# A change to a kernel

A Trainium2 kernel in raw Bass. Each change is traced through the code before it is run; then its result is given, and at the end why.

## The inputs

From the reference program:

~~~python
D_MODEL = 2048
BATCH = 1
SEQ = 256
DEPTH = 2
PLE_DIM = 256
EPS = 1e-6
RW_HEAD_DIM = 64
RW_WIDTH = D_MODEL // 4
RW_HEADS = RW_WIDTH // RW_HEAD_DIM
RW_DECAY_RANK = 32
RW_AAA_RANK = 32
RW_GATE_RANK = 96
RW_LN_EPS = 64e-5
RW_COLS = 3 * RW_WIDTH + RW_DECAY_RANK + RW_AAA_RANK + RW_GATE_RANK
GD_HEAD_DIM = 128
GD_WIDTH = 3 * D_MODEL // 8
GD_HEADS = GD_WIDTH // GD_HEAD_DIM
GD_CONV = 5
GD_CHUNK = 64
GD_COLS = 4 * GD_WIDTH + 4 * GD_HEADS
ML_V_DIM = 128
ML_QK_DIM = 64
ML_WIDTH = D_MODEL - RW_WIDTH - GD_WIDTH
ML_HEADS = ML_WIDTH // ML_V_DIM
ML_CHUNK = 64
ML_GATE_CAP = 15.0
ML_COLS = 2 * ML_HEADS * ML_QK_DIM + 2 * ML_WIDTH + 4 * ML_HEADS
N_IN = RW_COLS + GD_COLS + ML_COLS
D_FF = 11 * D_MODEL // 4
FFN_CONV = 3
kernel_name = "hybrid_rwkv7_gdn_mlstm_encoder"
~~~

The reference program's inputs, by name, type and shape:

~~~text
x: float32 [1, 256, 2048]
p: float32 [2, 1, 256, 256]
norm_mix: float32 [2, 2048]
w_in: float32 [2, 2048, 7120]
rw_shift_mu: float32 [2, 2, 1696]
rw_w0: float32 [2, 2, 512]
rw_w2: float32 [2, 2, 32, 512]
rw_a0: float32 [2, 2, 512]
rw_a2: float32 [2, 2, 32, 512]
rw_g2: float32 [2, 96, 512]
rw_k_k: float32 [2, 512]
rw_k_a: float32 [2, 512]
rw_r_k: float32 [2, 8, 64]
rw_ln_g: float32 [2, 512]
rw_ln_b: float32 [2, 512]
gd_conv_w: float32 [2, 5, 2304]
gd_a_log: float32 [2, 2, 6]
gd_dt_bias: float32 [2, 2, 6]
gd_norm_g: float32 [2, 128]
ml_i_bias: float32 [2, 2, 6]
ml_f_bias: float32 [2, 2, 6]
ml_norm_g: float32 [2, 768]
w_out: float32 [2, 2048, 2048]
norm_ffn: float32 [2, 2048]
w_up: float32 [2, 2048, 11264]
ffn_conv_w: float32 [2, 3, 11264]
ffn_conv_b: float32 [2, 11264]
w_down: float32 [2, 5632, 2048]
norm_ple: float32 [2, 2048]
w_ple_gate: float32 [2, 2048, 2048]
w_ple_proj: float32 [2, 256, 2048]
norm_final: float32 [2048]
~~~

## The kernel

This version passes the check below. Parts that the changes do not touch are left out, as marked.

~~~python
from contextlib import ExitStack
import math
import concourse.bass as bass
from concourse import mybir
from concourse.bass import ds
F32 = mybir.dt.float32
F32R = mybir.dt.float32r
BF16 = mybir.dt.bfloat16
I16 = mybir.dt.int16
ALU = mybir.AluOpType
ACT = mybir.ActivationFunctionType
AX_X = mybir.AxisListType.X
# ... lines 13 to 17 left out
def trunk(nc, x, p, norm_mix, w_in, rw_shift_mu, rw_w0, rw_w2, rw_a0, rw_a2, rw_g2, rw_k_k, rw_k_a,
# ... lines 19 to 22 left out
    T = x.shape[1]
# ... lines 24 to 32 left out
    GP, MP = GH // 2, MH // 2
# ... lines 34 to 85 left out
    with ExitStack() as ctx:
# ... lines 87 to 119 left out
        LEVELS, HB = 6, P // 2
        lev = [sb(f"lev{d}", [P, LEVELS, HB], BF16) for d in range(2)]
        pred = [sb(f"pred{d}", [P, 2, P], BF16) for d in range(2)]
        centre = sb("centre", [P, P])
        one_h = sb("one_h", [P, P], BF16)
# ... lines 125 to 147 left out
        scores = [sb("scores0", [P, 4, 4, P]), at("scores1", [P, 4, 4, P], sc1_place)]
# ... lines 149 to 183 left out
        w2sb = scores[0][0:2 * RD, 0:2, :, :].rearrange("p a b c -> p (a b c)").rearrange("p (d c) -> p d c", d=2)
        g2sb = scores[0][0:RG, 3, :, :].rearrange("p b c -> p (b c)")
# ... lines 186 to 201 left out
        ufg = [scores[d][:, 0, 2:4, :] for d in range(2)]
        S0g = [scores[d][:, 0, 0:2, :] for d in range(2)]
        pT = XS[0][:, :, :].rearrange("p a c -> p (a c)").rearrange("p (k t) -> p k t", t=T)
        ps = [ctx.enter_context(nc.psum_tensor(f"ps{i}", [P, 512], F32)) for i in range(8)]
        NAMES = """consts masks h_in rows_in mixp_in pin_in proj_in nf_in mixp_free w2_in mln_in
            landed0 landed1 landed2 landed3 hi_ready lo_ready slot_done par_turned par_ready h_ready h_chunk rms_ready rstd_ready rep_psum rep_ready ut_psum ut_hi ut_ready
            blk_low blk_evac blk_centre blk_taps lora_act lora_psum lora_ready gate_psum gate_ready
            rw_sq rw_ssq rw_rn rw_vt rw_vtc rw_cs rw_exp rw_cf rw_coef rw_sqd rw_ops rw_nt rw_sc rw_scc rw_masked rw_pv rw_rf
# ... lines 210 to 218 left out
        S = {n: sem(n) for n in NAMES}
# ... lines 220 to 222 left out
        LEV = LEVELS
        SMALL = 4
        assert LEV == SMALL + 2 and 1 << (SMALL + 1) == 32
        EARLY = HALVES = (slice(0, HB), slice(HB, P))
# ... lines 227 to 267 left out
        def ml_flat(d):
            return scores[d][:, :, :, :].rearrange("p a b c -> p (a b c)")[:, 0:4 * T]\
                .rearrange("p (h j t) -> p h j t", h=2, j=2)
        def ml_diag(d):
            flat = scores[d][:, :, :, :].rearrange("p a b c -> p (a b c)")
# ... lines 273 to 358 left out
        def _(pool):
# ... lines 360 to 362 left out
            for dst, v in ((ones[:], 1.0), (one_h[:], 1.0), (ident[:], 0.0), (headones[:], 0.0), (prow, 0.0),
# ... lines 364 to 379 left out
            for d in range(2):
                step, cm = ((1, -1), (-1, 1))[d]
                for j in range(2):
                    sel(pred[d][:, j, :], one_h[:], ALU.is_gt, 0, [[step, P]], cm)
            pool.drain()
            for m in range(LEVELS):
                b = 1 << m
                for d in range(2):
                    cols = lev_full[d][:, m, :].rearrange("p (n w) -> p n w", w=2 * b)
                    early, late = (cols[:, :, 0:b], cols[:, :, b:2 * b])[::1 - 2 * d]
                    one3 = one_h[:, :].rearrange("p (n w) -> p n w", w=2 * b)[:, :, 0:b]
# ... lines 391 to 398 left out
            for d in range(2):
                for half in HALVES:
                    pool.tensor_copy(lev[d][half, :, :], lev_full[d][half, :, half])
            pool.drain().then_inc(S["masks"], 1)
            with pool.Fori(0, DEPTH) as L:
# ... lines 404 to 424 left out
                def rw_masks(c, output):
                    n8 = pool.snap(L * (8 * RC) + 8 * c)
                    for d in range(2):
                        step, cm = ((1, -1), (-1, 1))[d]
                        pool.wait_ge(S["rw_scc"], n8 + ((5 if output else 3) + d))
                        pool.tensor_tensor(pst[:, 0:1], ident[:, 0:1], ident[:, 0:1], ALU.mult)
                        if output:
                            sel(scores[d][:, 3, :, :], scores[d][:, 3, :, :], ALU.is_ge, 0, [[0, 4], [step, P]], cm)
                        else:
                            sel(scores[d][:, 0:2, :, :], scores[d][:, 0:2, :, :], ALU.is_ge, -1, [[1, 2], [0, 4], [step, P]], cm)
# ... lines 435 to 481 left out
                for i in range(GP):
# ... lines 483 to 488 left out
                        pool.wait_ge(S["gd_arg"], pool.snap(n * 2) + 1)
                        split_lo(sg, SL_OUT + 1)
                    for j in range(2):
                        for d in range(2):
                            step, cm = ((1, -1), (-1, 1))[d]
                            pool.wait_ge(S["gd_d"], pool.snap(n * 2) + (2 * d + j + 1))
                            pool.tensor_tensor(pst[:, 0:1], ident[:, 0:1], ident[:, 0:1], ALU.mult)
                            sel(scores[d][:, j, :, :], scores[d][:, j, :, :], ALU.is_ge, j - 1, [[0, 4], [step, P]], cm)
                            pool.drain().then_inc(S["gd_dm"], 1)
                    pool.wait_ge(S["inv_tn1"], pool.snap(L * (2 * (RC + GP)) + (i * 2 + 2 * RC)) + 2)
                    if i:
                        add_partial(ng, -2)
                        split_lo(sg, SL_OUT + 2)
                    split_lo(sg, SL_OUT + 3)
                    if i:
                        add_partial(ng, -1)
                    split_lo(sg, SL_OUT + 4)
                    add_partial(ng, 0)
                    split_lo(sg, SL_OUT + 5)
                    for d in range(2):
                        step, cm = ((1, -1), (-1, 1))[d]
                        pool.wait_ge(S["ml_d"], n + (d + 1))
                        pool.tensor_tensor(pst[:, 0:1], ident[:, 0:1], ident[:, 0:1], ALU.mult)
                        dg = ml_diag(d)
                        for h in range(2):
                            sel(dg[h], dg[h], ALU.is_ge, 0, [[0, 2], [step, P]], cm)
                        pool.drain().then_inc(S["ml_dm"], 1)
                    split_lo(sg, SL_OUT + 6)
                    split_lo(sg, SL_OUT + 7)
                    add_partial(ng, 1)
                pool.wait_ge(S["yt_ready"], L * 8 + (2 * GP + 2))
                add_partial(ng, 2)
                add_partial(ng, 3)
                with pool.Fori(0, NU) as i:
                    pool.wait_ge(S["up_vconv"], L * NU + (i + 2))
                    pool.tensor_tensor(up_buf(0), up_buf(0), up_buf(1), ALU.mult)
                    pool.drain()
                    pool.tensor_copy(ghi[:, ds(i * 4, 4), :], up_buf(0))
                    pool.drain()
                    pool.tensor_tensor(glo[:, ds(i * 4, 4), :], up_buf(0), ghi[:, ds(i * 4, 4), :].bitcast(F32),
                                       ALU.subtract).then_inc(S["up_done"], 1)
        @block.tensor
        def _(pe):
            pe.sem_inc(S["slot_done"], RING)
            pe.sem_inc(S["lo_ready"], RING)
            pe.sem_inc(S["wo_added"], 2)
            for credit in ("mixp_free", "up_gsum", "up_vsum", "up_gconv", "up_vconv", "up_done"):
                pe.sem_inc(S[credit], 1)
            pe.wait_ge(S["consts"], 1)
            def mm(o_, a, b, start, stop):
                return pe.matmul(o_, a, b, start=start, stop=stop, skip_group_check=True)
            def turn(o_, a):
                n = a.shape[0]
                return pe.transpose(o_, a, ident[0:n, 0:n])
            def slot_wait(base, slot):
                pe.wait_ge(S["lo_ready"], base + (RING + slot + 1))
            def product(o_, a, b, first, last):
                mm(o_, a[0], b[0], first, False)
                mm(o_, a[0], b[1], False, False)
                return mm(o_, a[1], b[0], False, last)
            def wparts(slot, kk, lo, n):
                return tuple(w[:, slot % RING, kk, lo:lo + n] for w in (whi, wlo))
            def turn_params(banks):
                for j in range(PT):
                    last = turn(ps[banks[j // 4]][:, (j % 4) * P:(j % 4 + 1) * P], prow[:, j, :])
                last.then_inc(S["par_turned"], 1)
            def token_product(hi, lo, slot0, base, kt, bank_of, before=None, after=None, at_slot=None):
                for i in range(NO):
                    if before:
                        before(i)
                    for k in range(kt // KS):
                        slot = slot0 + kt // KS * i + k
                        if at_slot:
                            at_slot(i, k)
                        slot_wait(base, slot)
                        for t in range(NT):
                            for kk in range(KS):
                                c = KS * k + kk
                                last = product(ps[bank_of(i, t)][:, :], (hi[:, c, t * P:(t + 1) * P], lo[:, c, t * P:(t + 1) * P]),
                                               wparts(slot, kk, 0, 512), c == 0, c == kt - 1)
# ... lines 569 to 574 stand in the diff
                for j, matrix in enumerate((ident, centre)):
                    for t in range(NT):
                        last = mm(ps[banks[1]][:, j * T + t * P:j * T + (t + 1) * P], zrw[:, c + 2 * RC, t * P:(t + 1) * P], matrix[:],
                                  True, True)
                last.then_inc(S["rw_vt"], 1)
            def rw_coefficients(n):
                pe.wait_ge(S["rw_cf"], n + 1)
                for t in range(NT):
                    last = mm(ps[2][:, 2 * t:2 * t + 2], ch[:, 3, t * P:(t + 1) * P], headones[:, 0:P:64], True, True)
                last.then_inc(S["rw_coef"], 1)
            def rw_strict(c, n2):
                for d in range(2):
                    pe.wait_ge(S["rw_ops"], n2 + (d + 1))
                    for h in range(2):
                        for t in range(NT):
                            hp = slice(64 * h, 64 * h + 64)
                            last = mm(ps[4 * d + h][:, t * P:(t + 1) * P], KB[d][hp, 1, t * P:(t + 1) * P],
                                      ARC[c % 2][d][hp, t, 0, :], True, True)
                    last.then_inc(S["rw_nt"], 1)
            def rw_scores(c, d):
                for h in range(2):
                    for t in range(NT):
                        hp = slice(64 * h, 64 * h + 64)
                        last = mm(ps[4 * d + 2 - h][:, t * T:(t + 1) * T], KB[d][hp, 0, t * P:(t + 1) * P],
                                  ARC[c % 2][d][hp, t, :, :], True, True)
                last.then_inc(S["rw_sc"], 1)
            def invert(m2, nt, between=None, inside=None):
                ml = pe.snap(m2 * LEV)
                ms = pe.snap(m2 * SMALL)
                mt = (pe.snap(m2 * (SMALL // 2)), pe.snap(m2 * (LEV // 2)))
                for lv in range(LEV):
                    for d in range(2):
                        E, F = EARLY[d], LATE[d]
                        if inside and (lv, "x", d) in inside:
                            inside[lv, "x", d]()
                        if lv == 0:
                            pe.wait_ge(S["inv_tn1"], m2 + (d + 1))
                        elif lv <= SMALL:
                            pe.wait_ge(S["inv_tn"], ms + (2 * lv - 1 + d))
                        else:
                            pe.wait_ge(S["inv_tq"], m2 + (d + 1))
                        for j in range(4):
                            cols = slice(HB * j, HB * j + HB)
                            if lv < LEV - 1:
                                for half in HALVES:
                                    last = mm(ps[4 * d][half, cols], nt(d, j)[half, half], TNb[d][half, j, :], True, True)
                            else:
                                last = mm(ps[4 * d][F, cols], nt(d, j)[E, F], TNb[d][E, j, :], True, True)
                        last.then_inc(S["inv_x"], 1)
                    for d in range(2):
                        E, F = EARLY[d], LATE[d]
                        if inside and (lv, "t", d) in inside:
                            inside[lv, "t", d]()
                        pe.wait_ge(S["inv_xs"], ml + (2 * lv + d + 1))
                        if lv == LEV - 1 and d == 0:
                            pe.wait_ge(S["inv_th"], m2 + 1)
                        elif lv:
                            pe.wait_ge(S[f"inv_tt{d}"], mt[d] + lv)
                        if lv == LEV - 2:
                            for j in range(4):
                                last = mm(ps[4 * d][E, HB * j:HB * j + HB], TTb[d][E, j, :], XSb[d][E, j, :], True, True)
                            last.then_inc(S["inv_q"], 1)
                        for j in range(4):
                            cols = slice(HB * j, HB * j + HB)
                            if lv < LEV - 1:
                                for half in HALVES:
                                    last = mm(ps[4 * d + 2][half, cols], XSb[d][half, j, :], TTb[d][half, j, :], True, True)
                            else:
                                last = mm(ps[4 * d + 2][E, cols], XSb[d][F, j, :], TT[d][F, j, F], True, True)
                        last.then_inc(S["inv_t"], 1)
                    if between and lv in between:
                        between[lv]()
            def inverted(m2, d):
                if d:
                    pe.wait_ge(S["inv_tt1"], m2 * (LEV // 2) + LEV)
                else:
                    pe.wait_ge(S["inv_th"], m2 + 2)
            def turn_chunk(q, g, bank):
                pe.wait_ge(S["h_chunk"], q)
                for t in range(NT):
                    for c in range(4):
                        last = turn(ps[bank + t][:, c * P:(c + 1) * P], H[:, t, (4 * g + c) * P:(4 * g + c + 1) * P])
# ... lines 657 to 661 left out
            for L in range(DEPTH):
                base = pe.snap(L * SL)
                hq = L * (3 * NO)
                def turn_scales(q, bank):
                    pe.wait_ge(S["rstd_ready"], q)
                    for t in range(NT):
                        last = mm(ps[bank][:, t * P:(t + 1) * P], small[:, 4 + t:5 + t].to_broadcast([P, P]), ident[:], True, True)
# ... lines 669 to 705 left out
                        pe.wait_ge(S["ut_ready"], L * 24 + (4 if L else 2))
                    if i == 1:
                        pe.wait_ge(S["rep_ready"], L * 2 + 1)
                    for k in range(KSLOTS):
                        slot = SL_IN + KSLOTS * i + k
                        if i == 0 and k in (2, 4, 6):
                            pe.wait_ge(S["ut_ready"], L * 24 + (k + 2))
                        if i == 0 and k == 2:
                            for chunk in (2, 3):
                                turn_chunk(hq + NO, chunk, 2 * (chunk - 2))
                        if i == 0 and k == 7:
                            turn_scales(L * 3 + 1, 3)
                        slot_wait(base, slot)
                        for c in range(len(tiles or ())):
                            off = 2 * RD * c if kind == "lora" else P * c
                            for kk in range(KS):
                                u = KS * k + kk
                                hi, lo = wparts(slot, kk, off, P)
                                mm(ps[g + c][:, :], hi, upair[:, u, :, :], u == 0, False)
                                last = mm(ps[g + c][:, 0:T], lo, uhi[:, u, :], False, u == KT - 1)
                        for t in range(0 if tiles else NT):
                            w = width((kind, b, c0, tiles))
                            for kk in range(KS):
                                u = KS * k + kk
                                last = product(ps[g + t][:, 0:w], (uhi[:, u, t * P:(t + 1) * P], ulo[:, u, t * P:(t + 1) * P]),
                                               wparts(slot, kk, 0, w), u == 0, u == KT - 1)
                        last.then_inc(S["slot_done"], 1)
                        beside(i, k)
                def gate_sums():
                    pe.wait_ge(S["gd_gl"], L + 1)
                    for d in range(2):
                        for t in range(NT):
                            mm(ps[5][:, 2 * GH * t + GH * d:2 * GH * t + GH * d + GH], incl[d][:],
                               gates[:, 0, t, GH * d:GH * d + GH], True, True)
                    for t in range(NT):
                        last = mm(ps[5][:, 64 + 2 * GH * t:64 + 2 * GH * (t + 1)], ones[:], gates[:, 0, t, :], True, True)
                    last.then_inc(S["gd_cum"], 1)
                def rw_pair(c, more):
                    n = pe.snap(L * RC + c)
                    n2 = pe.snap(n * 2)
                    n4 = pe.snap(n * 4)
                    n8 = pe.snap(n * 8)
                    m2 = pe.snap(L * (2 * (RC + GP)) + c * 2)
                    ar, vt = ARC[c % 2], Vm[c % 2]
                    def output_scores():
                        if c:
                            pe.wait_ge(S["rw_yc"], n)
                        for d in range(2):
                            pe.wait_ge(S["rw_scc"], n8 + (d + 3))
                            for h in range(2):
                                for t in range(NT):
                                    hp = slice(64 * h, 64 * h + 64)
                                    last = mm(ps[4 * d + 1 + 2 * h][:, T * (1 - h) + t * P:T * (1 - h) + (t + 1) * P], KB[d][hp, 1, t * P:(t + 1) * P],
                                              ar[d][hp, t, 1, :], True, True)
                            last.then_inc(S["rw_sc"], 1)
                    def keys_turned():
                        for d in range(2):
                            pe.wait_ge(S["rw_scc"], n8 + (d + 5))
                            F = FIRST[d]
                            for j in range(2):
                                last = turn(ps[4 * d + 3][:, T + j * P:T + (j + 1) * P], KB[d][:, j, F * P:(F + 1) * P])
                            last.then_inc(S["rw_sc"], 1)
                        if more:
                            rw_norms(c + 1, n + 1)
                    def second_scores():
                        rw_scores(c, 1)
                        pe.wait_ge(S["rw_scc"], n8 + 1)
                    def early_values():
                        pe.wait_ge(S["rw_scc"], n8 + 8)
                        pe.wait_ge(S["rw_vtc"], n + 1)
                        pe.wait_ge(S["rw_masked"], n4 + 2)
                        if more:
                            pe.wait_ge(S["rw_rn"], n + 2)
                            pe.wait_ge(S["rw_vtc"], n + 2)
                        for d in range(2):
                            F = FIRST[d]
                            for h in range(2):
                                last = mm(ps[4 * d + 3][:, 64 * h:64 * h + 64], scores[d][:, 0, 2 * h + F, :],
                                          vt[:, F, 64 * h:64 * h + 64], True, True)
                            last.then_inc(S["rw_pv"], 1)
# ... lines 786 to 794 stand in the diff
                        pe.wait_ge(S["rw_rf"], n2 + (d + 1))
                        for h in range(2):
# ... lines 797 to 802 stand in the diff
                        F = FIRST[d]
# ... lines 804 to 809 stand in the diff
                        mm(ps[4 * d + 2][:, 0:P], ar[d][:, B, 0, :], S0[d][:, 0, :], True, False)
                        for h in range(2):
# ... lines 812 to 817 stand in the diff
                        for h in range(2):
# ... lines 819 to 824 stand in the diff
                        rw_coefficients(n + 1)
                        rw_strict(c + 1, pe.snap(n2 + 2))
                    pe.wait_ge(S["rw_masked"], n4 + 4)
                    for d in range(2):
                        F, B = FIRST[d], 1 - FIRST[d]
                        y = ps[4 * d + 3]
                        mm(y[:, B * P:(B + 1) * P], ar[d][:, B, 1, :], S0[d][:, 0, :], True, False)
                        for t, u in ((B, 1), (F, 0)):
                            for h in range(2):
                                o_ = y[:, t * P + 64 * h:t * P + 64 * h + 64]
                                mm(o_, scores[d][:, 1, 2 * h + t, :], vt[:, t, 64 * h:64 * h + 64], False, False)
                                last = mm(o_, scores[d][:, 3, 2 * h + t, :], uf[d][:, u, 64 * h:64 * h + 64], False, True)
                        last.then_inc(S["rw_y"], 1)
                pe.wait_ge(S["lora_ready"], L * 4 + RC)
                rw_coefficients(pe.snap(L * RC))
                pe.wait_ge(S["blk_evac"], nb + NB)
                rw_strict(0, pe.snap(L * (2 * RC)))
                pe.wait_ge(S["gate_ready"], L + 1)
                for c in range(RC):
                    rw_pair(c, c < RC - 1)
                pe.wait_ge(S["ml_g"], L + 1)
                for j in range(2):
                    for d in range(2):
                        for t in range(NT):
                            last = turn(ps[(1, 6)[j]][0:MH, d * T + t * P:d * T + (t + 1) * P],
                                        gy[:, 0, t, 2 * MH * j + MH * d:2 * MH * j + MH * d + MH])
                last.then_inc(S["ml_rt"], 1)
                mh = slice(0, MH)
                def ml_pair(n, n2, stage):
                    if stage == 1:
                        pe.wait_ge(S["ml_in"], n + 1)
                        for d in range(2):
                            for h in range(2):
                                last = mm(ps[4 * d + 3][:, h * T:(h + 1) * T], small[mh, 8 + h:9 + h].to_broadcast([MH, P]),
                                          mrow[d], True, True)
                            last.then_inc(S["ml_mb"], 1)
                    if stage == 2:
                        pe.wait_ge(S["ml_arg"], n2 + 2)
                        for h in range(2):
                            hp = slice(64 * h, 64 * h + 64)
                            for j in range(NT):
                                last = mm(ps[4 * h + 3][:, j * T:(j + 1) * T], KB[0][hp, 1, j * P:(j + 1) * P],
                                          KB[0][hp, 0, :], True, True)
                        last.then_inc(S["ml_sc"], 1)
                    if stage in (4, 5):
                        d = stage - 4
                        if d == 0:
                            pe.wait_ge(S["ml_p"], n2 + 2)
                        else:
                            pe.wait_ge(S["ml_numc"], n2 + 1)
                        for h in range(2):
                            for t in range(NT):
                                js = [j for j in range(NT) if (j <= t if d == 0 else j >= t)]
                                for j in js:
                                    last = mm(ps[4 * h + 3][:, t * (P + 1):(t + 1) * (P + 1)],
                                              ml_flat(d)[:, h, j, t * P:(t + 1) * P], V1[:, j, h, 0:P + 1], j == js[0],
                                              j == js[-1])
                        last.then_inc(S["ml_num"], 1)
                def ml_back():
                    pe.wait_ge(S["ml_rows"], L + 1)
                    for j, rowt in enumerate((TN[0], TT[0])):
                        rr = mono(rowt[0:MH, :, :], 4)
                        for d in range(2):
                            for t in range(NT):
                                q = (4 * j + 2 * d + t) * MH
                                last = mm(ps[6][:, q:q + MH], rr[:, d * T + t * P:d * T + (t + 1) * P], ident[0:MH, 0:MH], True, True)
                    last.then_inc(S["ml_back"], 1)
                def turn_out(g):
                    if g == 0:
                        pe.wait_ge(S["rw_done"], L * RC + RC)
                        cols = [P * c for c in range(4)]
                    else:
                        pe.wait_ge(S["gd_done"], L * GP + g)
                        pe.wait_ge(S["wo_evac"], L * (GP * NO) + (NO * g - 1))
                        cols = [c0 + T * (g - 1) + P * c for c0 in (RW, RW + GW) for c in range(2)]
                    for t in range(NT):
                        for c, col in enumerate(cols):
                            last = turn(ps[(1, 5)[t]][:, c * P:(c + 1) * P], YB[:, t, col:col + P])
                        last.then_inc(S["yt_psum"], 1)
                def out_slot(g, s, banks=OUT_BANKS):
# ... lines 905 to 917 left out
                for i in range(GP):
                    n = pe.snap(L * GP + i)
                    n2 = pe.snap(n * 2)
                    m2 = pe.snap(L * (2 * (RC + GP)) + (i * 2 + 2 * RC))
# ... lines 922 to 924 left out
                    for j, bank in enumerate((7, 5)):
                        last = mm(ps[bank][:, :], ones[:], mono(KB[j][:, :, :], 2), True, True)
# ... lines 927 to 967 left out
                    invert(m2, lambda d, j: scores[d][:, 2, j, :], {lv: lambda lv=lv: ml_pair(n, n2, lv) for lv in (1, 2, 4, 5)},
                           {(0, "x", 1): lambda: out_slot(i, 1), (0, "t", 0): before_t, (2, "t", 0): lambda: out_slot(i, 2),
                            (LEV - 2, "t", 0): lambda: out_slot(i, 3), (LEV - 1, "t", 0): lambda: out_slot(i, 4)})
                    out_slot(i, 5)
                    for d in range(2):
                        F = FIRST[d]
                        inverted(m2, d)
# ... lines 975 to 979 left out
                    for d in range(2):
# ... lines 981 to 985 left out
                        for h in range(2):
                            j = 2 * h + F
                            mm(ps[4 * d + 3][:, j * P:(j + 1) * P], scores[d][:, 3, j, :], ufg[d][:, h, :], True, True)
# ... lines 989 to 1002 left out
                    for d in range(2):
                        B = 1 - FIRST[d]
                        pe.wait_ge(S["gd_usc"], n2 + (d + 1))
                        for h in range(2):
                            j = 2 * h + B
                            last = mm(ps[4 * d + 3][:, j * P:(j + 1) * P], scores[d][:, 3, j, :], KBt[d][:, h, :], True, True)
# ... lines 1009 to 1086 left out
        def _(act):
# ... lines 1088 to 1148 left out
            def t1(m2, between=None):
                ml = act.snap(m2 * LEV)
                ms = act.snap(m2 * SMALL)
                for lv in range(LEV):
                    if lv == LEV - 2:
                        for d in range(2):
                            act.wait_ge(S["inv_q"], m2 + (d + 1))
                            a(TNb[d][EARLY[d], :, :], third(ps[4 * d][EARLY[d], 0:2 * P], 4), ACT.Copy)\
                                .then_inc(S["inv_tq"], 1)
                    for d in range(2):
# ... lines 1159 to 1166 left out
                        elif lv == SMALL:
                            for half in HALVES:
                                last = a(TT[d][half, :, half], third(ps[4 * d + 2][half, 0:2 * P], 4), ACT.Copy)
# ... lines 1170 to 1180 left out
            def turned_hi(psum_sem, hi_sem, q8, row=None, groups=range(4), first=0):
                for g in groups:
                    for t in range(NT):
                        act.wait_ge(S[psum_sem], q8 + (2 * g + t + 1))
                        bank = third(ps[(first + 2 * g) % 8 + t][:, :], 4)
                        if row is None:
                            last = a(uhi[:, 4 * g:4 * g + 4, t * P:(t + 1) * P], bank, ACT.Copy)
                        for c in range(4 if row is not None else 0):
                            k = 4 * g + c
                            last = a(uhi[:, k, t * P:(t + 1) * P], bank[:, c, :], ACT.Copy, scale=par[:, row + k:row + k + 1])
# ... lines 1191 to 1198 left out
            for L in range(DEPTH):
# ... lines 1200 to 1318 left out
                def rw_pair(c, more):
# ... lines 1320 to 1322 left out
                    m2 = act.snap(L * (2 * (RC + GP)) + c * 2)
                    for h in range(2):
                        for d in range(2):
                            act.wait_ge(S["rw_sc"], n6 + (d + 1))
                            a(scores[d][:, 0:2, 2 * h:2 * h + 2, :],
                              ps[4 * d + 2 - h][:, :].rearrange("p (t k c) -> p k t c", t=2, k=2), ACT.Copy).then_inc(S["rw_scc"], 1)
                    def between_levels(lv):
                        if lv == 0:
                            for d in range(2):
                                act.wait_ge(S["rw_sc"], n6 + (d + 3))
                                for h in range(2):
                                    last = a(scores[d][:, 3, 2 * h:2 * h + 2, :],
                                             third(ps[4 * d + 1 + 2 * h][:, T * (1 - h):T * (2 - h)], 2), ACT.Copy)
                                last.then_inc(S["rw_scc"], 1)
                            if more:
                                rw_keys(c + 1)
                        if lv == 1:
                            for d in range(2):
                                act.wait_ge(S["rw_sc"], n6 + (d + 5))
                                a(mono(KBt[d][:, :, :], 2), ps[4 * d + 3][:, T:2 * T], ACT.Copy).then_inc(S["rw_scc"], 1)
# ... lines 1343 to 1353 left out
                    t1(m2, between_levels)
                    for src, dst, k, done in (("rw_u", uf, 0, "rw_uf"), ("rw_pv2", rf, 1, "rw_rf2"), ("rw_u2", uf, 1, "rw_uf2")):
                        for d in range(2):
                            bank = {"rw_u": ps[4 * d][:, 0:P], "rw_pv2": ps[4 * d + 2][:, 0:P], "rw_u2": ps[4 * d][:, P:2 * P]}[src]
                            act.wait_ge(S[src], n2 + (d + 1))
                            a(dst[d][:, k, :], bank, ACT.Copy).then_inc(S[done], 1)
# ... lines 1360 to 1379 left out
                for i in range(GP):
# ... lines 1381 to 1385 left out
                    m2 = act.snap(L * (2 * (RC + GP)) + (i * 2 + 2 * RC))
# ... lines 1387 to 1397 left out
                    for d in range(2):
                        for j in range(2):
                            act.wait_ge(S["gd_arg"], n4 + (2 * d + j + 1))
                            a(scores[d][:, j, :, :], scores[d][:, j, :, :], ACT.Exp).then_inc(S["gd_d"], 1)
# ... lines 1402 to 1411 left out
                    def between_levels(lv):
# ... lines 1413 to 1415 left out
                        if lv == LEV - 2:
                            partial_out(ng, sg, 1)
                            split_out(sg, lg, 7)
                    t1(m2, between_levels)
# ... lines 1420 to 1492 left out
                for i in range(NO):
                    first = SL_DOWN + FT // KS * i + AHEAD
                    split_hi(sl, la, first if i else first + 2, first + TURN_SLOT)
                    if i:
                        squares(hq, i - 1, mono(scores[1][:, 0, :, :]))
# ... lines 1498 to 1528 left out
        def _(v):
# ... lines 1530 to 1556 left out
            def turned_lo(hi_sem, ready_sem, q8, row=None, groups=range(4), first=0):
                for g in groups:
                    for t in range(NT):
                        v.wait_ge(S[hi_sem], q8 + (2 * g + t + 1))
                        bank = third(ps[(first + 2 * g) % 8 + t][:, :], 4)
                        if row is None:
                            last = v.tensor_tensor(ulo[:, 4 * g:4 * g + 4, t * P:(t + 1) * P], bank,
                                                   uhi[:, 4 * g:4 * g + 4, t * P:(t + 1) * P].bitcast(F32), SUB)
                        for c in range(4 if row is not None else 0):
                            k = 4 * g + c
                            last = v.scalar_tensor_tensor(ulo[:, k, t * P:(t + 1) * P], bank[:, c, :], par[:, row + k:row + k + 1],
# ... lines 1568 to 1584 left out
            def invert_start(d, nt):
                v.drain()
                for half in HALVES:
                    v.tensor_tensor(TTb[d][half, :, :], nt[half, :, half], bmid(lev[1 - d][half, 0, :], 4), MUL)
                v.drain()
                v.transpose(mono(TNb[d]), mono(TTb[d])).then_inc(S["inv_tn1"], 1)
            def invert(m2, between=None, before_last=None):
                ml = v.snap(m2 * LEV)
                for lv in range(LEV):
                    for d in range(2):
                        if before_last and lv == 0 and d == 1:
                            before_last()
                        v.wait_ge(S["inv_x"], ml + (2 * lv + d + 1))
                        if lv < LEV - 1:
                            v.tensor_tensor(XSb[d], third(ps[4 * d][:, 0:2 * P], 4), bmid(lev[d][:, lv + 1, :], 4), MUL)\
                                .then_inc(S["inv_xs"], 1)
                        else:
                            v.tensor_copy(mono(XSb[d][LATE[d], :, :]), ps[4 * d][LATE[d], 0:2 * P]).then_inc(S["inv_xs"], 1)
                    for d in range(2):
                        if lv >= SMALL and d:
                            continue
                        v.wait_ge(S["inv_t"], ml + (2 * lv + d + 1))
                        if lv < SMALL:
                            v.transpose(mono(TNb[d]), ps[4 * d + 2][:, 0:2 * P]).then_inc(S["inv_tn"], 1)
                        elif lv == SMALL:
                            for half in HALVES:
                                last = v.tensor_copy(TT[0][half, :, half], third(ps[2][half, 0:2 * P], 4))
                            last.then_inc(S["inv_th"], 1)
                        else:
                            v.tensor_copy(TT[0][EARLY[0], :, LATE[0]], third(ps[2][EARLY[0], 0:2 * P], 4)).then_inc(S["inv_th"], 1)
                    if between:
                        between(lv)
# ... lines 1617 to 1638 left out
            for L in range(DEPTH):
# ... lines 1640 to 1675 left out
                for i, (kind, b, c0, tiles) in enumerate(blocks):
# ... lines 1677 to 1695 left out
                    if i == NB - 2:
                        for d in range(2):
                            rw_decays(0, d)
                        v.tensor_copy(scores[0][:, 2, :, :], bmid(ident[:, :], 4))
# ... lines 1700 to 1770 left out
                def rw_start(n2):
                    for d in range(2):
                        v.wait_ge(S["rw_nt"], n2 + (d + 1))
                        v.tensor_copy(st[:, 3, d:d + 1], ps[4 * d][:, 0:1])
                        for h in range(2):
                            v.copy_predicated(mono(scores[d][:, 2, 2 * h:2 * h + 2, :]), mono(pred[d][:, :, :]).bitcast(I16),
                                              ps[4 * d + h][:, 0:T])
                        invert_start(d, scores[d][:, 2, :, :])
                def rw_pair(c, more):
                    n = v.snap(L * RC + c)
                    n2 = v.snap(n * 2)
                    m2 = v.snap(L * (2 * (RC + GP)) + c * 2)
# ... lines 1783 to 1793 left out
                    invert(m2, between_levels)
# ... lines 1795 to 1810 left out
                v.tensor_copy(scores[1][:, 2, :, :], bmid(ident[:, :], 4))
# ... lines 1812 to 1890 left out
                for i in range(GP):
                    n = v.snap(L * GP + i)
                    n2 = v.snap(n * 2)
                    m2 = v.snap(L * (2 * (RC + GP)) + (i * 2 + 2 * RC))
                    n4 = v.snap(n2 * 2)
                    def exponents(d, j):
                        v.wait_ge(S["gd_gb"], n4 + (2 * d + j + 1))
                        for h in range(2):
                            for t in range(NT):
                                u = 2 * h + t
                                last = v.tensor_scalar(scores[d][:, j, u, :], ps[2 + d if j else 4 * d][:, u * P:(u + 1) * P],
                                                       gs[:, 8 + 2 * t + d, h:h + 1], 0.0, SUB, MIN)
                        last.then_inc(S["gd_arg"], 1)
                    def masked_scores(d, j):
                        v.wait_ge(S["gd_dm"], n4 + (2 * j + d + 1))
                        for h in range(2):
                            pp = ps[6 + h][:, :].rearrange("p (t j c) -> p t j c", t=2, j=2)
                            o_, mask = scores[d][:, 2 + j, 2 * h:2 * h + 2, :], scores[d][:, j, 2 * h:2 * h + 2, :]
# ... lines 1909 to 1929 left out
                    for d in range(2):
                        masked_scores(d, 0)
                        v.drain()
                        v.tensor_tensor(scores[d][:, 2, :, :], scores[d][:, 2, :, :], bmid(ident[:, :], 4), ADD)
                        invert_start(d, scores[d][:, 2, :, :])
                    invert(m2, lambda lv: lv and ml_pair(i, n, n2, lv), products)
                    v.wait_ge(S["gd_vtc"], n + 1)
                    v.wait_ge(S["gd_ktc"], n + 1)
                    for d in range(2):
                        F = FIRST[d]
                        v.wait_ge(S["inv_t"], m2 * LEV + (2 * LEV - 1 + d))
# ... lines 1941 to 2109 left out
~~~

## The check

Each version is built for the chip and then run in the instruction-level simulator with its race detector on. The run must end, and the outputs must be finite and agree with the reference within bounds. A version can fail by a data race, a semaphore race, a deadlock, NaN or inf, wrong values, a read of memory that it has not written, or a refusal by the build. The simulator fills memory that was never written with NaN and refuses most reads of bytes that still belong to an earlier tile.

## Change 1, to the kernel above

~~~diff
--- before.py
+++ after.py
@@ -569,6 +569,12 @@
                         last.then_inc(S["slot_done"], 1)
                     if after:
                         after(i)
+            unread = [lev[0][:, 0:4, :], ps[2][:, T:2 * T]]
+            def keep_busy():
+                mm(unread[1], one_h[:, :], unread[0], True, True)
+            def keep_quarters_busy():
+                for half in HALVES:
+                    mm(unread[1][half, :], one_h[half, half], unread[0][half, :, :], True, True)
             def rw_norms(c, n, banks=(1, 5)):
                 pe.wait_ge(S["rw_sq"], n + 1)
                 mm(ps[banks[0]][:, 0:T], headones[:], ch[:, 2, :], True, True).then_inc(S["rw_ssq"], 1)
@@ -786,9 +792,11 @@
                     hooks = {0: output_scores, 1: keys_turned, 4: early_values}
                     if not more:
                         hooks[3] = gate_sums
-                    invert(m2, lambda d, j: scores[d][:, 2, j, :], hooks,
-                           {(0, "x", 1): lambda: rw_scores(c, 0), (0, "t", 0): second_scores,
-                            (0, "t", 1): lambda: pe.wait_ge(S["rw_scc"], n8 + 2)})
+                    inside = {(lv, phase, 0): keep_quarters_busy for lv in range(2, LEV) for phase in "xt"}
+                    inside[0, "x", 1] = lambda: rw_scores(c, 0)
+                    inside[0, "t", 0] = second_scores
+                    inside[0, "t", 1] = lambda: pe.wait_ge(S["rw_scc"], n8 + 2)
+                    invert(m2, lambda d, j: scores[d][:, 2, j, :], hooks, inside)
                     for d in range(2):
                         F = FIRST[d]
                         inverted(m2, d)
@@ -797,6 +805,8 @@
                             last = mm(ps[4 * d][:, 64 * h:64 * h + 64], TT[d][:, 2 * h + F, :], rf[d][:, 0, 64 * h:64 * h + 64],
                                       True, True)
                         last.then_inc(S["rw_u"], 1)
+                    keep_busy()
+                    keep_busy()
                     if not more:
                         pe.wait_ge(S["gd_cumc"], L + 1)
                     for d in range(2):
@@ -804,6 +814,8 @@
                         pe.wait_ge(S["rw_uf"], n2 + (d + 1))
                         mm(ps[4 * d + 1][:, 0:P], KBt[d][:, 0, :], vt[:, F, :], True, False)
                         mm(ps[4 * d + 1][:, 0:P], KBt[d][:, 1, :], uf[d][:, 0, :], False, True).then_inc(S["rw_state"], 1)
+                    keep_busy()
+                    keep_busy()
                     for d in range(2):
                         B = 1 - FIRST[d]
                         pe.wait_ge(S["rw_s0"], n2 + (d + 1))
@@ -812,6 +824,8 @@
                             last = mm(ps[4 * d + 2][:, 64 * h:64 * h + 64], scores[d][:, 0, 2 * h + B, :],
                                       vt[:, B, 64 * h:64 * h + 64], False, h == 1)
                         last.then_inc(S["rw_pv2"], 1)
+                    keep_busy()
+                    keep_busy()
                     for d in range(2):
                         B = 1 - FIRST[d]
                         pe.wait_ge(S["rw_rf2"], n2 + (d + 1))
@@ -819,6 +833,8 @@
                             last = mm(ps[4 * d][:, P + 64 * h:P + 64 * h + 64], TT[d][:, 2 * h + B, :],
                                       rf[d][:, 1, 64 * h:64 * h + 64], True, True)
                         last.then_inc(S["rw_u2"], 1)
+                    keep_busy()
+                    keep_busy()
                     for d in range(2):
                         pe.wait_ge(S["rw_uf2"], n2 + (d + 1))
                     if more:
~~~

### Trace

1. The diff by hunk.
 - Hunk 1 adds `unread`, which holds `lev[0][:, 0:4, :]` and `ps[2][:, T:2 * T]`, plus two TensorE helpers. `keep_busy` issues one matmul. `keep_quarters_busy` issues two, one per 64-row half.
 - Hunk 2 calls `keep_quarters_busy` from `inside` at (lv, "x", 0) and (lv, "t", 0) for lv 2 to 5. The three old hooks stay.
 - Hunk 3 adds two `keep_busy` calls after `rw_u`.
 - Hunk 4 adds two after `rw_state`.
 - Hunk 5 adds two after `rw_pv2`.
 - Hunk 6 adds two after `rw_u2`.
 - No semaphore is added and no wait removed.

2. Shapes and operand legality. T = 256, P = 128, HB = 64. `lev[0][:, 0:4, :]` is [128, 4, 64] bf16, which gives 256 moving columns. `one_h` is [128, 128] bf16. The output `ps[2][:, 256:512]` is 256 fp32 columns inside one 2 KiB bank. In the halved form the stationary operand is 64x64, the moving one 64x256, and the output sits on partitions 0–63 or 64–127, the same placement that `invert` gives its own half matmuls. The operands are legal for TensorE.

3. Are `lev` and `one_h` written before they are read? GpSimd fills both before `pool.drain().then_inc(S["masks"], 1)`. PE waits on `consts` at the top, and the line that orders PE against `masks` is not printed. However, `invert_start` on VectorE already reads `lev[1 - d]`, and the XSb multiplies read `lev[d][:, lv + 1, :]`. PE waits on `inv_tn1` and `inv_xs` from those before lv 2. VectorE's own wait for `masks` is in left-out lines. Nothing printed points to an unwritten read.

4. Are the bytes `ps[2][:, 256:512]` live? `rw_scores(c, 0)` at h = 0 writes all of `ps[2]`. ScalarE copies it out and raises `rw_scc` to n8+1. `second_scores` ends with `pe.wait_ge(S["rw_scc"], n8 + 1)` at (0, "t", 0), before any added matmul. Inside the inversion the products use columns 0:256, and `rw_pv2` uses 0:128. The next pair's `rw_scores` overwrites the upper half from the same engine. No byte of a wanted value is lost.

5. Does `start=True` on the upper half spoil an accumulation in bank 2? The Trainium skill's page on PSUM says such a matmul clears the written bits over the whole bank on its quadrants, without touching data. The only multi-matmul group in `ps[2]` is `rw_pv2`, which opens with `True, False` and closes at h == 1. The `keep_busy` calls fall before or after that loop, never inside. This closes.

6. The remaining question is the bank itself: can another engine be reading `ps[2]` columns 0:256 while PE writes columns 256:512 on the same partitions? The PSUM page says two engines on one bank and quadrant at once raise a collision, even at disjoint columns, and that a guard must be by bank.

7. The middle trip, lv = 2 to lv = 3.
 - At lv 2, phase "t", d = 0, PE writes `ps[2][half, cols]` and increments `inv_t`.
 - VectorE waits for that value, then runs `v.transpose(mono(TNb[d]), ps[4 * d + 2][:, 0:2 * P])` with d = 0. This reads `ps[2]` on all 128 partitions and increments `inv_tn` when done.
 - PE continues with d = 1. It waits `inv_xs` at ml+6, which VectorE raises before that transpose because both XSb operations come first in its loop. It also waits on `inv_tt1` from ScalarE.
 - `hooks` has keys 0, 1 and 4, plus 3 in the last pair, so nothing runs after lv 2.
 - At lv 3, phase "x", d = 0, the code calls `inside[lv, "x", d]()` first. Only afterwards comes `pe.wait_ge(S["inv_tn"], ms + (2 * lv - 1 + d))`, which is ms+5.
 The two added writes to bank 2 thus stand in front of the wait that would certify the transpose's read. Nothing printed orders them.

8. First trip, lv = 2. The hook after lv 1, `keys_turned`, waits for `rw_scc` at n8+5 and n8+6 from ScalarE; these copies follow ScalarE's lv 0 work. With `more` set it adds the wait on `rw_sq` in `rw_norms`. No printed line makes those depend on VectorE's transpose of `ps[2]` at lv 1, so the lv 2 write is not shown ordered either.

9. Last inversion trip, lv = 5. After lv 4, VectorE copies `ps[2][half, 0:2 * P]` into `TT[0]` and raises `inv_th`. PE waits for `inv_th` at m2+1 only at lv 5, phase "t", d = 0, and that wait is after the `inside` call there as well. At (5, "x", 0) the hook `early_values` has run, but its waits, `rw_scc`, `rw_vtc`, `rw_masked` and `rw_rn`, do not name `inv_th`. The gap repeats.

10. The tail. After `inverted(m2, 0)` waits for `inv_th` at m2+2, VectorE has finished with `ps[2]`, so hunk 3 is clear of that reader. Hunk 5 is not: PE increments `rw_pv2` for d = 0 and d = 1 and immediately issues two full-height writes to bank 2. ScalarE, on `rw_pv2`, reads `ps[4 * d + 2][:, 0:P]`, which is `ps[2]` for d = 0. The wait on `rw_rf2` comes after the `keep_busy` calls. For d = 1 the read is of `ps[6]` and does not matter. In hunk 6, PE has already waited for `rw_rf2`, so that read is over.

11. Does the passing code guard by bank rather than by byte? `keys_turned` writes `ps[4 * d + 3][:, T:2 * T]` only after `rw_scc` at n8+5+d, the ScalarE read of columns 0:T in that same bank. That fits a bank-wide rule. Which granularity the detector uses is otherwise not printed.

12. No semaphore count changes, so a hang or a semaphore race has no source, and the values stay right if the bank is not checked. The riskiest access is the write at (3, "x", 0) beside VectorE's transpose of `ps[2]`, with a second case after `rw_pv2`. Both are unordered on every schedule in each inversion. The forecast is a PSUM bank conflict reported as a race, met in the first `rw_pair`.

Verdict before the run: it fails with a data race (chance of passing: 14 in 100).

### Result

The version failed with a data race.

~~~text
PsumBankConflict: PSUM bank conflict (core 0): PE WRITE(ps2) and the earlier DVE READ(ps2) both use PSUM bank 2, partitions 0-31, and nothing orders them: the earlier instruction is DVE instruction #395 and engine PE is only synchronized with DVE instructions through #394.
Prior Instruction I-22792 : DVE StreamTranspose wait:S[inv_t]>=3 out=[dt.float32@TN0_92_set:[[512, 128], [1, 256]]] in=[dt.float32@ps2_set:[[512, 128], [1, 256]]]  update:S[inv_tn]++1
Current Instruction I-5569 :  PE Matmult out=[dt.float32@ps2_set+256:[[512, 64], [1, 256]]] in=[dt.bfloat16@lev0_67_set:[[384, 64], [1, 256]], dt.bfloat16@one_h_72_set:[[128, 64], [1, 64]]] start_tensor_calc=True stop_tensor_calc=True tile_size=(64, 64) tile_position=(0, 0) 
~~~

## Trying a fix

Step 8 found this: `inv_t` >= 3 is level 1, d = 0, so DVE #395 is its transpose of `ps2`, and the PE matmul at `ps2_set+256` is the level 2 fill. Steps 7, 9 and 10 name the sibling gaps, patched too; bank 2 needs its readers' waits first.

~~~diff
--- before.py
+++ after.py
@@ -793,5 +793,13 @@
                     if not more:
                         hooks[3] = gate_sums
-                    inside = {(lv, phase, 0): keep_quarters_busy for lv in range(2, LEV) for phase in "xt"}
+                    def bank_read_then_busy(lv):
+                        if lv <= SMALL:
+                            pe.wait_ge(S["inv_tn"], m2 * SMALL + (2 * lv - 1))
+                            pe.wait_ge(S["inv_tt0"], m2 * (SMALL // 2) + lv)
+                        else:
+                            pe.wait_ge(S["inv_th"], m2 + 1)
+                        keep_quarters_busy()
+                    inside = {(lv, "x", 0): lambda lv=lv: bank_read_then_busy(lv) for lv in range(2, LEV)}
+                    inside.update({(lv, "t", 0): keep_quarters_busy for lv in range(2, LEV - 1)})
                     inside[0, "x", 1] = lambda: rw_scores(c, 0)
                     inside[0, "t", 0] = second_scores
@@ -825,4 +833,5 @@
                                       vt[:, B, 64 * h:64 * h + 64], False, h == 1)
                         last.then_inc(S["rw_pv2"], 1)
+                    pe.wait_ge(S["rw_rf2"], n2 + 1)
                     keep_busy()
                     keep_busy()
~~~

The waits cover VectorE's transpose, ScalarE's likely `TTb[0]` copy, the `inv_th` copy and the `rw_rf2` read. None needs a later PE step. The (5, "t", 0) fill goes: `ps[2][E, cols]` is next written from rows `F`, another row tile, without a certain wait between; the (5, "x", 0) fill is certified through `inv_xs`. A bank 2 reader in left-out lines remains the risk. Chance of passing: 84 in 100.

The patched version passed the check.

The run confirms that the patched version passes; it was not run on a chip. The patch cures the fault: bank 2's readers are awaited before the fills. It gives up the fill at `(5, "t", 0)`, the phase "x" fills of levels 2 to 4 now come after the `inv_tn` wait, the level 5 one comes after an `inv_th` wait but still before that of `inv_tq`, and the post-`rw_pv2` fills come after the `rw_rf2` wait for d = 0 but still before that for d = 1. The `inv_tt0` wait rests on a guess at left-out ScalarE lines. Neither that wait nor the `rw_rf2` one was tested alone.

## Why change 1 failed

The deciding rule, from the message and the Trainium skill's PSUM page: two engines on one bank and quadrant must be ordered, whatever the columns.

In the kernel before the change, the first level 2 write to `ps[2]` comes in phase "t", after the `inv_tn` wait. A chip could be harmed too: the page has such overlaps raise `PSUM_COLLISION` and corrupt the reads.

The trace in hindsight. The forecast was right. Steps 6 and 8 decided it. Step 7's pair, one level later, has the same gap, yet step 12 names it first, "the write at (3, "x", 0)"; the message shows (2, "x", 0). Step 12's "in each inversion" is false: only the `rw_pair` inversions gain calls; the `GP` loop's `invert` does not. The case after `rw_pv2` comes after the inversion. Step 11's open point, which granularity the detector uses, is settled by the message: the bank and its partitions, not the columns. Step 9 (`rw_masked`, `rw_rn` sources) and step 5's "only" (other groups' banks) rested on left-out lines. Step 10's second fault, after `rw_pv2`, was not reported; the patched version waits for `rw_rf2` there.

To carry over. When filler matmuls go into unused columns of a PSUM bank, check that every other engine's read or write of that bank, on the quadrants that the filler writes, is ordered against the filler; for an earlier access, a wait that stands just after the hook that issues the filler comes too late.
